# A change to a kernel

A Trainium2 kernel in Tile. Each change is traced through the code before it is run; then its result is given, and at the end why.

## The inputs

From the reference program:

~~~python
D_MODEL = 1024
BATCH = 1
SEQ = 512
DEPTH = 2
DA_HEADS = 4
DA_QK_DIM = 64
DA_V_DIM = 2 * DA_QK_DIM
DA_ROT_DIM = DA_QK_DIM // 4
ROPE_THETA = 500000.0
Q_BLOCK = 128
RET_HEADS = 4
RET_QK_DIM = 32
RET_V_DIM = 2 * RET_QK_DIM
RET_THETA = 10000.0
RET_CHUNK = 128
POOL_GROUPS = 4
POOL_DIM = 64
POOL_WINDOWS = (2, 4, 8, 16)
DA_WIDTH = DA_HEADS * DA_V_DIM
RET_WIDTH = RET_HEADS * RET_V_DIM
POOL_WIDTH = POOL_GROUPS * POOL_DIM
MIX_WIDTH = DA_WIDTH + RET_WIDTH + POOL_WIDTH
SPLIT_SIZES = (DA_HEADS * 2 * DA_QK_DIM, DA_HEADS * 2 * DA_QK_DIM, DA_WIDTH,
               RET_HEADS * RET_QK_DIM, RET_HEADS * RET_QK_DIM, RET_WIDTH, RET_WIDTH,
               POOL_WIDTH)
IN_WIDTH = 2560
D_FF = 2816
CONV_WIDTH = 3
EPS = 1e-6
HEAD_DIM = 64
N_HEADS_TOTAL = D_MODEL // HEAD_DIM
N_SB_HEADS = N_HEADS_TOTAL // 4
DIL_GROUPS = ((128, 1), (512, 4), (2048, 16))
N_DIL_GROUPS = len(DIL_GROUPS)
HEADS_PER_GROUP = (N_HEADS_TOTAL - N_SB_HEADS) // N_DIL_GROUPS
def setup_inputs(seed=0):
    out = dict(first_inputs(seed))
    for name, value in second_inputs(seed + 1).items():
        if name != "x":
            out[name + "_2"] = value
    return out
def setup_inputs(seed=0):
    import zlib
    import numpy as np
    out = dict(_drawn_inputs(seed))
    spreads = {}
    factors = {'norm_ffn1_2': 4.159, 'norm_mix_2': 3.731, 'norm_ffn2_2': 4.237}
    for name, (base, spread) in spreads.items():
        noise = np.random.default_rng([zlib.crc32(name.encode()), seed]).standard_normal(out[name].shape)
        drawn = base * np.exp(spread * noise) if base else spread * noise
        out[name] = __import__('jax').numpy.asarray(drawn.astype(out[name].dtype))
    for name, factor in factors.items():
        out[name] = (out[name] * factor).astype(out[name].dtype)
    return out
~~~

## The kernel

This version passes the check below. Parts that the changes do not touch are left out, as marked.

~~~python
import math
from contextlib import ExitStack
import ml_dtypes
import numpy as np
import concourse.bass as bass
import concourse.tile as tile
from concourse import mybir
from concourse._compat import with_exitstack
F32 = mybir.dt.float32
F32R = mybir.dt.float32r
BF = mybir.dt.bfloat16
AF = mybir.ActivationFunctionType
OP = mybir.AluOpType
AX = mybir.AxisListType.X
L = 2
D = 1024
T = 512
NT = T // 128
KD = D // 128
FF = 2816
KF = FF // 128
EPS = 1e-6
NEG = -1e30
CHUNK = 1024
MM3 = 640
STAGES = [(kind, l) for l in range(L) for kind in ("mix1", "mlp1")]
STAGES += [(kind, l) for l in range(L) for kind in ("ffn1", "mix2", "ffn2")]
MIX_ORDER = (4, 5, 0, 1, 2, 6, 7, 3)
N_CHUNKS = {"mix1": 20 + 8, "mlp1": 2 * KF + KF, "ffn1": 3 * KF, "ffn2": 3 * KF, "mix2": 40 + 4 + 8}
class Stream:
    def __init__(self, nc, raw_pool, split_pool, n_raw, n_split):
        self.nc, self.raw_pool, self.split_pool = nc, raw_pool, split_pool
        self.n_raw, self.n_split = n_raw, n_split
        self.specs, self.raw, self.parts = [], {}, {}
        self.loaded = self.split = self.taken = 0
        self.done = set()
        self.oldest = 0
    def load_ahead(self):
        while self.loaded < len(self.specs) and self.loaded - self.split < self.n_raw:
            t = self.raw_pool.tile([128, CHUNK], F32, name="wraw")
            self.nc.sync.dma_start(t, self.specs[self.loaded])
            self.raw[self.loaded] = t
            self.loaded += 1
    def split_ahead(self):
        while self.split < len(self.specs) and self.split - self.oldest < self.n_split:
            self.load_ahead()
            t = self.raw.pop(self.split)
            hi = self.split_pool.tile([128, CHUNK], F32R, name="whi")
            lo = self.split_pool.tile([128, CHUNK], F32R, name="wlo")
            self.nc.scalar.activation(hi, t, AF.Copy)
            self.nc.vector.tensor_sub(lo, t, hi.bitcast(F32))
            self.parts[self.split] = (hi, lo)
            self.split += 1
            self.load_ahead()
    def take(self):
        i = self.taken
        self.taken += 1
        self.split_ahead()
        return i, self.parts[i]
    def release(self, i):
        self.done.add(i)
        del self.parts[i]
        while self.oldest in self.done:
            self.done.remove(self.oldest)
            self.oldest += 1
        self.split_ahead()
class Background:
    def __init__(self):
        self.work, self.credit = [], 0.0
class Block:
    def __init__(self, tc, ctx, a, out):
        self.tc, self.nc, self.a, self.out = tc, tc.nc, a, out
        pool = lambda name, bufs=1, **kw: ctx.enter_context(tc.tile_pool(name=name, bufs=bufs, **kw))
# ... lines 74 to 87 left out
    def tick(self, ns):
        self.clock += ns
        while self.pending and self.pending[0][0] <= self.clock:
            self.pending.pop(0)[2]()
        self.run_soon()
        for b in (self.bg, self.side):
            b.credit += ns
            while b.work and b.credit > 0:
                b.credit -= self.step(b)
            if not b.work:
                b.credit = min(b.credit, 0.0)
    @staticmethod
    def step(b):
        try:
            return next(b.work[0])
        except StopIteration:
            b.work.pop(0)
            return 0.0
    def after(self, ns, f):
        self.soon.append((self.clock + ns, f))
    def run_soon(self, always=False):
        while self.soon and (always or self.soon[0][0] <= self.clock):
            self.soon.pop(0)[1]()
    def until(self, ready):
        self.forced = True
        while not ready():
            self.run_soon(True)
            for b in (self.bg, self.side):
                if b.work:
                    self.step(b)
        self.forced = False
    def drain(self):
        self.until(lambda: not self.bg.work and not self.side.work)
    def bank(self, tag, name):
        return self.psum.tile([128, 512], F32, name=name, tag=tag)
    def flip(self):
        self.dense_tag = "b" if self.dense_tag == "a" else "a"
    def split_to(self, hi, lo, src):
        self.nc.scalar.activation(hi, src, AF.Copy)
        self.nc.vector.tensor_sub(lo, src, hi.bitcast(F32))
    def rstd(self, out, ss, n):
        w = ss.shape[-1]
        self.nc.gpsimd.tensor_scalar(out, ss, 1.0 / n, EPS, op0=OP.mult, op1=OP.add)
        self.nc.gpsimd.tensor_tensor(out, out, self.mhalf[:, :w], op=OP.pow)
    def load_gain(self, src):
        g = self.gains.tile([128, D], F32, name="gain")
        self.nc.sync.dma_start(g, bass.AP(tensor=src.tensor, offset=src.offset, ap=[[0, 128], [1, D]]))
        return g
    def mm3a(self, ps, w, h, first, last):
        mm = self.nc.tensor.matmul
        mm(ps, w[0], h[0], start=first, stop=False)
        mm(ps, w[0], h[1], start=False, stop=False)
        mm(ps, w[1], h[0], start=False, stop=last)
    def mm3b(self, ps, h, w, first, last):
        mm = self.nc.tensor.matmul
        mm(ps, h[0], w[0], start=first, stop=False)
        mm(ps, h[0], w[1], start=False, stop=False)
        mm(ps, h[1], w[0], start=False, stop=last)
    def square_sum(self, acc, src, scale=1.0):
        s = self.sq.tile([128, 512], BF, name="sqs")
        self.nc.scalar.activation(s, src, AF.Square, scale=scale, accum_out=acc)
    def x_ready(self, t, n, ss):
        self.square_sum(ss[:, n:n + 1], self.X[:, t, n * 512:(n + 1) * 512])
    def new_h(self):
        self.H = (self.keep.tile([128, KD, T], F32R, name="h_hi"), self.keep.tile([128, KD, T], F32R, name="h_lo"))
    def x_rstd(self, ss):
        r = self.small.tile([128, 2], F32, name="rs")
        self.nc.gpsimd.tensor_add(r[:, 0:1], ss[:, 0:1], ss[:, 1:2])
        self.rstd(r[:, 1:2], r[:, 0:1], D)
        return r[:, 1:2]
    def scaled_rows(self, t, r, gain):
        parts = []
        for n in range(2):
            xn = self.small.tile([128, 512], F32, name="xn", bufs=4)
            self.nc.vector.scalar_tensor_tensor(xn, self.X[:, t, n * 512:(n + 1) * 512], r,
                                                gain[:, n * 512:(n + 1) * 512], op0=OP.mult, op1=OP.mult)
            parts.append(xn)
        return parts
    def to_h(self, t, parts, tag):
        nc = self.nc
        for n in range(2):
            p = self.psum.tile([128, 4, 128], F32, name="ph", tag=tag)
            for j in range(4):
                nc.tensor.transpose(p[:, j, :], parts[n][:, j * 128:(j + 1) * 128], self.ident)
            hi = self.H[0][:, 4 * n:4 * n + 4, t * 128:(t + 1) * 128]
            lo = self.H[1][:, 4 * n:4 * n + 4, t * 128:(t + 1) * 128]
            self.split_to(hi, lo, p)
    def later(self, ns, t, f):
        self.pending.append((self.clock + ns, t, f))
        self.pending.sort(key=lambda x: x[0])
    def flush(self, t):
        while True:
            i = next((i for i, x in enumerate(self.pending) if x[1] <= t), None)
            if i is None:
                return
            self.pending.pop(i)[2]()
    def fm(self, evacs, halves=False):
        tag = self.dense_tag
        blocks = []
        n = self.n_half if halves else 0
        if halves and n < len(evacs):
            self.fm(evacs[:n], True)
            return self.fm(evacs[n:])
        groups = [evacs] if halves else [[e] for e in evacs]
        for group in groups:
            got = []
            for e in group:
                if not halves:
                    got.append((self.st.take(), self.bank(tag, "pa"), e))
            if halves:
                for h in range(2):
                    self.flush(2 * h + 1)
                    for j, e in enumerate(group):
                        if h == 0:
                            got.append((self.st.take(), self.bank(tag, "pa"), e))
                        (i, w), ps, _ = got[j]
                        c = slice(h * 256, (h + 1) * 256)
                        self.fm_block(ps, w, c, 256)
                        if h == 1:
                            self.st.release(i)
                            got[j][2](ps)
            else:
                for (i, w), ps, e in got:
                    self.fm_block(ps, w, slice(0, 512), 512)
                    e(ps)
                    self.st.release(i)
    def fm_block(self, ps, w, c, n):
        for k in range(KD):
            wk = [x[:, k * 128:(k + 1) * 128] for x in w]
            self.mm3a(ps[:, c], wk, [x[:, k, c] for x in self.H], k == 0, k == KD - 1)
            self.tick(MM3 * n / 512)
    def tm(self, nk, width, rows, evac, tag, tail=0, opens=False):
        per = CHUNK // width
        n_chunks = nk // per
        head = max(0, n_chunks - tail)
        ps = [self.psum.tile([128, width], F32, name="pb", tag=tag) for _ in range(NT)]
        def one(w, k, t):
            j = k % per
            wk = [x[:, j * width:(j + 1) * width] for x in w]
            self.mm3b(ps[t], rows(k, t), wk, k == 0, k == nk - 1)
            self.tick(MM3 * width / 512)
        for c in range(head):
            i, w = self.st.take()
            for k in range(c * per, (c + 1) * per):
                for t in range(NT):
                    one(w, k, t)
            self.st.release(i)
        if head == n_chunks:
            for t in range(NT):
                evac(t, ps[t])
            return
        got = []
        for t in range(NT):
            if opens:
                self.flush(max(self.opened, t))
            for c in range(n_chunks - head):
                if t == 0:
                    got.append(self.st.take())
                i, w = got[c]
                for k in range((head + c) * per, (head + c + 1) * per):
                    one(w, k, t)
                if t == NT - 1:
                    self.st.release(i)
            evac(t, ps[t])
    def finish(self, nk, rows, gain, scale=None, post=None, final=False):
# ... lines 253 to 256 left out
        ss = [self.small.tile([128, 2], F32, name=f"ss{t}", tag="ss", bufs=8) for t in range(NT)]
        if post is not None:
            y0 = [None] * NT
            ys = [self.small.tile([128, 4], F32, name=f"ys{t}", tag="ss", bufs=8) for t in range(NT)]
        def part0(t, ps):
            if post is None:
                x = self.X[:, t, :512]
                nc.vector.scalar_tensor_tensor(x, ps, scale, x, op0=OP.mult, op1=OP.add)
                self.x_ready(t, 0, ss[t])
            else:
                y0[t] = ps
                self.square_sum(ys[t][:, 0:1], ps)
                nc.vector.tensor_mul(ps, ps, post[:, :512])
        def part1(t, ps):
# ... lines 271 to 278 left out
            def add():
                nc.vector.tensor_mul(ps, ps, post[:, 512:])
                for n, src in ((0, y0[t]), (1, ps)):
                    x = self.X[:, t, n * 512:(n + 1) * 512]
                    nc.vector.scalar_tensor_tensor(x, src, ys[t][:, 3:4], x, op0=OP.mult, op1=OP.add)
                def sums():
                    self.x_ready(t, 0, ss[t])
                    normed(t)
                self.later(1900, t, sums)
            self.later(1200, t, add)
        def normed(t):
            self.x_ready(t, 1, ss[t])
            r = self.x_rstd(ss[t])
            def rows_of_h():
                parts = self.scaled_rows(t, r, gain)
                if final:
                    for n in range(2):
                        nc.sync.dma_start(self.out[0, t * 128:(t + 1) * 128, n * 512:(n + 1) * 512], parts[n])
                else:
                    inside = t < (2 if post is not None else NT - 1)
                    self.later(1800 if inside else math.inf, t, lambda: self.to_h(t, parts, first))
            self.later(2300, t, rows_of_h)
# ... lines 301 to 303 left out
        self.tm(nk, 512, rows, part1, last, tail=3 if post is None else 4)
# ... lines 305 to 308 left out
    def begin(self, gain):
# ... lines 310 to 319 left out
        def sums(t):
            ss = self.small.tile([128, 2], F32, name="ss", tag="ss", bufs=8)
            for n in range(2):
                self.x_ready(t, n, ss)
            r[t] = self.x_rstd(ss)
        def scaled(t):
            rows[t] = self.scaled_rows(t, r[t], gain)
        def chain(t):
            sums(t)
            scaled(t)
        def turn(t):
            self.to_h(t, rows.pop(t), "b")
            if t == 1:
                self.st.n_split, self.opened = n_split, 1
# ... lines 334 to 344 left out
    def mlp(self, conv, next_gain, final, post=None):
        nc = self.nc
        hid = (self.phase.tile([128, KF, T], F32R, name="hid_hi"), self.phase.tile([128, KF, T], F32R, name="hid_lo"))
        acts = {}
        def put(f, h):
            nc.scalar.activation(hid[0][:, f], h, AF.Copy)
            nc.vector.tensor_sub(hid[1][:, f], h, hid[0][:, f].bitcast(F32))
        def swiglu(i, ps):
            f, up = divmod(i, 2)
            if not up:
                g = self.phase.tile([128, 512], F32, name="act", bufs=3)
                nc.scalar.activation(g, ps, AF.Silu)
                acts[f] = g
            else:
                g = acts.pop(f)
                nc.vector.tensor_mul(g, g, ps)
                put(f, g)
        def conv_gelu(i, ps):
            f, val = divmod(i, 2)
            cw, cb = conv
            c = self.phase.tile([128, 512], F32, name="cv", tag="act", bufs=3)
# ... lines 366 to 382 left out
    def mlp1(self, l, next_gain, final):
        nc, a = self.nc, self.a
        cw = self.phase.tile([128, 3, 2 * KF], F32, name="cw")
        cb = self.phase.tile([128, 2 * KF + 12], F32, name="cb")[:, :2 * KF]
        nc.sync.dma_start(cw, a["conv_w"][l])
        nc.sync.dma_start(cb, a["conv_b"][l])
        post = a["norm_mlp_post"][l]
        self.mlp((cw, cb), next_gain, final, post)
    def ffn(self, l, next_gain, final):
        self.mlp(None, next_gain, final)
    def scratch(self, name):
        return self.phase.tile([128, 512], F32, name=name, tag="scr", bufs=self.n_scr)
    def spare(self, name):
        return self.small.tile([128, 512], F32, name=name, tag="xn", bufs=4)
    def rope(self, out, ps, mask, cos, sin):
        nc = self.nc
        sh = self.scratch("sh")
        nc.vector.stream_shuffle(sh, ps, mask)
        nc.vector.tensor_mul(out, ps, cos)
        nc.gpsimd.tensor_mul(sh, sh, sin)
        nc.gpsimd.tensor_add(out, out, sh)
    ROPE16 = [i ^ 8 if i < 16 else i for i in range(32)]
    ROPE32 = [i ^ 16 for i in range(32)]
    def fm_parts(self, tag, bufs):
        return [self.phase.tile([128, T], F32R, name=f"{tag}_{s}", tag=tag, bufs=bufs) for s in ("hi", "lo")]
    def other_tag(self):
        self.bg_tag = "b" if self.dense_tag == "a" else "a"
    def load_masks(self, n):
        consts = BF_CONSTS[:n]
        w = sum(n for _, n in consts)
        t = self.phase.tile([128, w], BF, name="masks")
        self.nc.gpsimd.dma_start(t, self.a["c_bf"][:, :w])
        at = 0
        for name, width in consts:
            setattr(self, name, t[:, at:at + width])
            at += width
        return t
    def mix1(self, l, next_gain, final):
        nc, a, ph = self.nc, self.a, self.phase
# ... lines 422 to 425 left out
        rope_da = ph.tile([128, 2, T], F32, name="rope_da")
# ... lines 427 to 431 left out
        v_da = ph.tile([128, NT, 512], F32, name="v_da")
        vg = ph.tile([128, NT, 512], F32, name="vg")
        mix = {None: None}
        self.mix_tiles = [self.fm_parts("mix", 16)]
        small = ph.tile([128, 56], F32, name="small")
        cols, lam, share = small[:, :8], small[:, 8:16], small[:, 16:50].rearrange("p (c n) -> p c n", c=2)
        load(cols, a["mix_cols"][l])
        pw = ph.tile([128, 2, 128], F32, name="pw")
        rope_q, rope_k = [], []
        def late_loads():
            load = nc.gpsimd.dma_start
            self.load_masks(3)
            for src, tabs in (("c_rope_rq", rope_q), ("c_rope_rk", rope_k)):
                for j in range(2):
                    tabs.append(self.spare(src[2:] + str(j)))
                    load(tabs[j], a[src][:, j])
            nc.gpsimd.memset(pw, 0.0)
            for s in range(2):
                p = slice(64 * s, 64 * s + 64)
                load(pw[p, :, p], a["pool_w"][l, p])
            load(share, a["c_share"])
        post = a["norm_mix_post"][l]
        neglam = lam[:, 5:6]
        def lambdas():
            nc.vector.tensor_mul(lams[:, 0], lams[:, 0], lams[:, 1])
            nc.vector.tensor_mul(lams[:, 2], lams[:, 2], lams[:, 3])
            nc.vector.reduce_sum(lam[:, 0:1], lams[:, 0], axis=AX)
            nc.vector.reduce_sum(lam[:, 1:2], lams[:, 2], axis=AX)
            nc.scalar.activation(lam[:, 2:4], lam[:, 0:2], AF.Exp)
            nc.vector.tensor_sub(lam[:, 4:5], lam[:, 3:4], lam[:, 2:3])
            nc.vector.tensor_scalar(lam[:, 5:6], lam[:, 4:5], -lam_init, None, op0=OP.add)
            nc.vector.tensor_scalar(cols[:, 0:1], cols[:, 0:1], 1.0 - lam_init, None, op0=OP.mult)
        fm, u = {}, {}
        new_fm = lambda name, dt=F32: ph.tile([128, T], dt, name="fm" + name, tag="fm", bufs=10)
        def to_fm(name, mask, tab):
            def evac(ps):
                fm[name] = new_fm(name)
                self.rope(fm[name], ps, mask, *tab)
            return evac
        def to_parts(name, free):
            def evac(ps):
                raw = self.scratch("raw")
                self.rope(raw, ps, self.ROPE16, *rope_da)
                def split():
                    self.until(lambda: free in mix)
                    fm[name] = new_fm(name + "h", F32R), new_fm(name + "l", F32R)
                    self.split_to(*fm[name], raw)
                    fm[name, "at"] = self.clock
                self.after(4500, split)
            return evac
        def to_u(c):
            def evac(ps):
                self.until(lambda: ("scored", 1) in mix)
                u[c] = new_fm(f"u{c}")
                nc.scalar.activation(u[c], ps, AF.Copy)
            return evac
        def to_tm(dst):
            def evac(t, ps):
                nc.scalar.activation(dst[:, t], ps, AF.Copy)
            return evac
# ... lines 492 to 495 left out
        def to_vg(t, ps):
            nc.scalar.activation(vg[:, t, :256], ps[:, :256], AF.Copy)
            nc.scalar.activation(vg[:, t, 256:], ps[:, 256:], AF.Silu)
        self.tm(KD, 512, h_rows, to_vg, dense, tail=4, opens=True)
        late_loads()
        lambdas()
        self.tm(KD, 512, h_rows, to_tm(v_da), dense, tail=1)
# ... lines 503 to 511 left out
        def rows(k, t):
            k = MIX_ORDER[k]
            self.until(lambda: k in mix)
            return [x[:, t * 128:(t + 1) * 128] for x in mix[k]]
        self.finish(KD, rows, next_gain, post=post, final=final)
    def new_mix(self):
        return self.mix_tiles.pop() if self.mix_tiles else self.fm_parts("mix", 16)
    def diff_attention(self, fm, v, neglam, gcol, mix):
        nc = self.nc
        units = [(h, t) for h in range(4) for t in range(NT)]
        raw, e, at, rec, o, oms = {}, {}, {}, {}, {}, {}
        def scores(h, t):
            n = 128 * (t + 1)
            q, k = fm[f"q{h}"], fm[f"k{h}"]
            if t == 0:
                rec[h] = self.small.tile([128, NT, 2], F32, name="rec", bufs=4)
            st = self.small.tile([128, 8], F32, name="st")
# ... lines 529 to 547 left out
        def weigh(h, t):
            n = 128 * (t + 1)
            es, st = raw.pop((h, t))
            r = rec[h][:, t]
            nc.vector.reciprocal(r, st[:, 4:6])
            nc.vector.scalar_tensor_tensor(st[:, 6:7], r[:, 1:2], st[:, 4:5], neglam, op0=OP.mult, op1=OP.mult)
            x0, x1 = es[0][1], es[1][1]
            nc.vector.scalar_tensor_tensor(x0[:, :n], x1[:, :n], st[:, 6:7], x0[:, :n], op0=OP.mult, op1=OP.add)
            e[h, t] = x0
        def turn(h, t):
            n = 128 * (t + 1)
            x = e.pop((h, t))
            ps = self.bank(self.bg_tag, "pat")
            for b in range(t + 1):
                nc.tensor.transpose(ps[:, b * 128:(b + 1) * 128], x[:, b * 128:(b + 1) * 128], self.ident)
            y = self.scratch("at")
            nc.scalar.activation(y[:, :n], ps[:, :n], AF.Copy)
            at[h, t] = y
        def values(h, t):
            y = at.pop((h, t))
            if t == 0:
                o[h] = self.psum.tile([128, NT, 128], F32, name="po", tag=self.bg_tag)
                oms[h] = self.small.tile([128, 3, NT], F32, name="oms")
# ... lines 571 to 573 left out
            s = self.sq.tile([128, 512], BF, name="sqs")
# ... lines 575 to 578 left out
        def norm(h):
            m = oms.pop(h)
            nc.vector.tensor_mul(m[:, 2], m[:, 1], rec[h][:, :, 0])
            x = self.scratch("on").rearrange("p (t d) -> p t d", t=NT)
            nc.vector.tensor_mul(x, o.pop(h), m[:, 2, :, None].to_broadcast([128, NT, 128]))
            return x
        def store(h, x):
            ps = self.bank(self.bg_tag, "pot")
            for t in range(NT):
                nc.tensor.transpose(ps[:, t * 128:(t + 1) * 128], x[:, t], self.ident)
            mix[h] = self.new_mix()
            self.split_scaled(mix[h], ps, gcol)
# ... lines 591 to 612 left out
    def split_scaled(self, dst, ps, col):
        nc = self.nc
        nc.scalar.activation(dst[0], ps, AF.Identity, bias=0.0, scale=col)
        nc.vector.scalar_tensor_tensor(dst[1], ps, col, dst[0].bitcast(F32), op0=OP.mult, op1=OP.subtract)
    def retention(self, fm, vg, gcols, mix):
        nc = self.nc
        mm = nc.tensor.matmul
# ... lines 620 to 623 left out
        ps = self.bank(self.bg_tag, "pkt")
# ... lines 625 to 629 left out
        for h in range(4):
            p = slice(32 * h, 32 * h + 32)
            ps = self.psum.tile([128, NT, 128], F32, name="prs", tag=self.bg_tag)
# ... lines 633 to 640 left out
        for t in range(NT - 1):
            pst = self.psum.tile([128, 4, 64], F32, name="pst", tag=self.bg_tag)
            mm(pst, kt[:, t * 128:(t + 1) * 128], vg[:, t, :256], start=True, stop=True)
            x = self.phase.tile([128, 4, 64], F32, name="state", bufs=3)
# ... lines 645 to 653 left out
        xs = []
        for j in range(2):
            o = self.psum.tile([128, 2, 4, 64], F32, name="pr", tag=self.bg_tag)
            for t in (2 * j, 2 * j + 1):
# ... lines 658 to 660 left out
                if t > 0:
                    mm(o[:, t % 2], q[:, t * 128:(t + 1) * 128], state[t - 1], start=False, stop=True,
                       skip_group_check=True)
            ps = o.rearrange("p t h d -> p (t h) d")
            st = self.small.tile([128, 4, 8], F32, name="rst", bufs=2)
            nc.vector.reduce_sum(st[:, 0], ps, axis=AX, negate=True)
            nc.vector.tensor_scalar(st[:, 1], st[:, 0], 1.0 / 64, None, op0=OP.mult)
            x = self.scratch("rc").rearrange("p (g d) -> p g d", g=8)
            nc.vector.tensor_add(x, ps, st[:, 1, :, None].to_broadcast([128, 8, 64]))
            s = self.scratch("rsq").rearrange("p (g d) -> p g d", g=8)
            nc.gpsimd.tensor_mul(s, x, x)
            nc.vector.reduce_sum(st[:, 2], s, axis=AX)
            self.rstd(st[:, 3], st[:, 2], 64)
            nc.gpsimd.tensor_mul(s.rearrange("p (t h) d -> p t (h d)", t=2), x.rearrange("p (t h) d -> p t (h d)", t=2),
                                 sg[:, 2 * j:2 * j + 2])
            y = self.scratch("rn").rearrange("p (g d) -> p g d", g=8)
            nc.gpsimd.tensor_mul(y, s, st[:, 3, :, None].to_broadcast([128, 8, 64]))
            xs.append(y)
            if j == 1:
                mix["ret"] = True
            yield 2500
        yield 5000
        for c in range(2):
            ps = self.bank(self.bg_tag, "prt")
            for t in range(NT):
                src = xs[t // 2][:, 4 * (t % 2) + 2 * c:4 * (t % 2) + 2 * c + 2]
                nc.tensor.transpose(ps[:, t * 128:(t + 1) * 128], src.rearrange("p h d -> p (h d)"), self.ident)
            parts = self.new_mix()
            self.split_scaled(parts, ps, gcols[:, c:c + 1])
            mix[4 + c] = parts
            yield 1000
    def pooling(self, u, share, pw, gcols, mix):
        nc = self.nc
        upper = slice(64, 128)
        pooled = {}
        for c in (1, 0):
            x = u[c]
            for n in (1, 2, 4, 8)[:2 + 2 * c]:
                last = n == 2 * 4 ** c
                p = upper if last else slice(0, 128)
                y = self.scratch("pl")
                if last:
                    nc.scalar.activation(y[:64], x[:64], AF.Copy)
                nc.vector.tensor_copy(y[p, :n], x[p, :n])
                nc.gpsimd.tensor_add(y[p, n:], x[p, n:], x[p, :T - n])
# ... lines 706 to 713 left out
        for c in (1, 0):
            ps = self.bank(self.bg_tag, "ppy")
            nc.tensor.matmul(ps, pw[:, c], pooled[c], start=True, stop=True)
            parts = self.new_mix()
# ... lines 718 to 720 left out
    def mix2(self, l, next_gain, final):
        nc, a, ph = self.nc, self.a, self.phase
        self.n_scr = 9
        load = nc.gpsimd.dma_start
        masks = self.load_masks(len(BF_CONSTS))
        self.window_kq3 = masks[:, 384:768]
        self.other_tag()
        tri = ph.tile([128, 2, 128], F32R, name="tri")
        x = self.scratch("ld_tri")[:, :256].rearrange("p (a b) -> p a b", a=2)
        load(x, a["c_tri"])
        nc.vector.tensor_copy(tri, x)
        self.neg_tri, self.neg_ones = tri[:, 0], tri[:, 1]
        rope = ph.tile([128, 2, T], F32, name="rope")
        load(rope, a["c_rope16"])
        nc.scalar.preload_act_table_set("natural_log_exp_and_others")
        v = ph.tile([128, NT, 6, 3, 64], F32, name="v")
        nc.gpsimd.memset(v[:, :, :, 1], 1.0)
        v_sb = ph.tile([128, NT, 256], F32, name="v_sb")
        fm = {}
        new_fm = lambda name, dt=F32: ph.tile([128, T], dt, name="fm" + name, tag="fm", bufs=24)
        self.two = lambda name: (new_fm(name + "h", F32R), new_fm(name + "l", F32R))
        def dil(name):
            g = int(name[1]) // 2
            turned = lambda x: x.rearrange("p (i r) -> p i r", r=4) if g else x
            grouped = lambda x: x.rearrange("p (r i) -> p i r", r=4) if g else x
            def evac(ps):
                raw = new_fm("raw")
                self.rope(raw, ps, self.ROPE16, rope[:, 0], rope[:, 1])
                def split():
                    parts = self.two(name)
                    self.split_to(*[grouped(x) for x in parts], turned(raw))
                    fm[name] = parts
                    fm["at"] = self.clock
                self.after(5500, split)
            return evac
        def gate(j):
            def evac(ps):
                fm[f"g{j}"] = new_fm("g")
                nc.scalar.activation(fm[f"g{j}"], ps, AF.Sigmoid)
                for n in range(3 * (j - 12), 3 * (j - 11)):
                    nc.scalar.activation(fm[f"g{n}"], fm[f"g{n}"], AF.Sigmoid)
            return evac
        def plain(name, scale):
            def evac(ps):
                fm[name] = new_fm(name)
                nc.scalar.activation(fm[name], ps, AF.Copy, scale=scale)
            return evac
        def v_rows(g):
            def rows(k, t):
                return [self.tokens(x[:, k], g, t) for x in self.H]
            return rows
        def heads(ps):
            return ps.rearrange("p (a b d) -> p a b d", b=2, d=64)
        def to_v0_vsb(t, ps):
            nc.scalar.activation(v[:, t, 0:2, 0::2], heads(ps[:, :256]), AF.Copy)
            nc.scalar.activation(v_sb[:, t], ps[:, 256:], AF.Copy)
            fm["v", t] = True
        def to_v12(t, ps):
            nc.scalar.activation(v[:, t, 2:6, 0::2], heads(ps), AF.Copy)
            fm["w", t] = True
        o_dil, o_sb = {}, {}
        tag = self.dense_tag
        self.fm([plain("sq0", 0.125), plain("sk0", 1.0), plain("sq1", 0.125), plain("sk1", 1.0)], halves=True)
        self.bg.work.append(self.stick(fm, v_sb, o_sb))
        self.tm(KD, 512, v_rows(0), to_v0_vsb, tag, tail=1)
        self.fm([dil(n) for n in ("q0", "q2", "q4", "k0", "k2", "k4")])
        self.bg.work.append(self.dilated(0, fm, v, o_dil))
        self.tm(KD, 512, v_rows(1), to_v12, tag, tail=1)
        self.fm([dil(n) for n in ("q1", "q3", "q5", "k1", "k3", "k5")])
        self.bg.work.append(self.dilated(1, fm, v, o_dil))
        self.fm([plain(f"g{j}", 1.0) for j in range(12)])
        self.drain()
        self.fm([gate(j) for j in range(12, 16)])
        y, sums = [], []
        def split_sum():
            y.append(self.two("y"))
            self.split_to(*y[-1], sums.pop(0))
        for c in range(4):
            i, w = self.st.take()
            for j in range(2):
                n = 2 * c + j
                acc = []
                for s, src in enumerate((o_dil, o_sb)):
                    ps = self.bank(tag, "pp")
                    for k in range(2):
                        q = ((j * 2 + s) * 2 + k) * 128
                        self.mm3a(ps, [x[:, q:q + 128] for x in w], src[k], k == 0, k == 1)
                    g = fm.pop(f"g{8 * s + n}")
                    nc.vector.tensor_mul(g, g, ps)
                    acc.append(g)
                nc.gpsimd.tensor_add(acc[0], acc[0], acc[1])
                sums.append(acc[0])
                if n > 0:
                    split_sum()
# ... lines 815 to 817 left out
        rows = lambda k, t: [x[:, t * 128:(t + 1) * 128] for x in y[k]]
        self.finish(KD, rows, next_gain, scale=1.0, final=final)
    @staticmethod
    def tokens(x, g, t):
        return x[:, t::4] if g else x[:, t * 128:(t + 1) * 128]
    def dilated(self, half, fm, v, o_dil):
        nc = self.nc
        mm = lambda out, lhsT, rhs, start=True, stop=True: nc.tensor.matmul(out, lhsT, rhs, start=start, stop=stop,
                                                                            skip_group_check=True)
        names = [f"{a}{2 * g + half}" for a in "qk" for g in range(3)]
        rows = [slice(64 * s, 64 * s + 64) for s in range(2)]
        pair = self.window_kq[:, None, :].to_broadcast([128, 2, 256])
        while any(n not in fm for n in names):
# ... lines 831 to 833 left out
        mx = [self.small.tile([128, 3, 4], F32, name="mx", bufs=2) for _ in range(2)]
        def scored(ps, g, key, query):
            q, k = fm[f"q{2 * g + half}"], fm[f"k{2 * g + half}"]
            for j, (a, b) in enumerate(((0, 0), (0, 1), (1, 0))):
                for s, p in enumerate(rows):
                    mm(ps[s], k[a][p, key], q[b][p, query], j == 0, j == 2)
        def near(i):
            ps = [self.bank(self.bg_tag, "pst") for _ in rows]
            for b in (2 * i, 2 * i + 1):
                n = min(256, T - b * 128)
                at = (b % 2) * 256
                scored([x[:, at:at + n] for x in ps], 0, slice(b * 128, (b + 1) * 128), slice(b * 128, b * 128 + n))
            xs = []
            for s in range(2):
                x = self.scratch("es")
                if i == 0:
                    f = lambda a: a.rearrange("p (a b) -> p a b", a=2)
                    nc.vector.tensor_add(f(x), f(ps[s]), pair)
                else:
                    nc.vector.tensor_add(x[:, :384], ps[s][:, :384], self.window_kq3)
                xs.append(x)
            return xs
        def far(g, mask):
            ps = [self.psum.tile([128, 4, 128], F32, name="pst", tag=self.bg_tag) for _ in rows]
            for t in range(NT):
                c = slice(t * 128, (t + 1) * 128)
                scored([x[:, t] for x in ps], g, c, c)
            xs = []
            for s in range(2):
                x = self.scratch("es").rearrange("p (t i) -> p t i", t=4)
                nc.vector.tensor_add(x, ps[s], mask[:, None, :].to_broadcast([128, 4, 128]))
                xs.append(x)
            return xs
        def turned(blocks):
            ps = self.bank(self.bg_tag, "pm")
            for i, x in enumerate(blocks):
                nc.tensor.transpose(ps[:, i * 128:(i + 1) * 128], x, self.ident)
            return ps
        def far_max(s, g, x):
            ps = turned([x[:, t] for t in range(NT)])
            nc.vector.reduce_max(mx[s][:, g], ps.rearrange("p (t i) -> p t i", t=4), axis=AX)
        def maxima(s, g):
            ps = self.bank(self.bg_tag, "pmt")
            for t in range(NT):
                nc.tensor.transpose(self.tokens(ps, g, t), mx[s][:, g, t:t + 1].to_broadcast([128, 128]), self.ident)
            return ps
# ... lines 880 to 894 left out
        m = [self.spare("m") for _ in range(2)]
        of = lambda s, b, i: (x0 if b < 2 else x3)[s][:, (b % 2) * 256 + i * 128:(b % 2) * 256 + (i + 1) * 128]
        for s in range(2):
            ps = turned([of(s, 0, 1), of(s, 1, 0), of(s, 1, 1), of(s, 2, 0)])
# ... lines 899 to 903 left out
        for s in range(2):
            nc.scalar.activation(m[s], maxima(s, 1), AF.Copy)
        yield 1800
        for s in range(2):
            nc.vector.tensor_max(m[s], m[s], maxima(s, 0))
        yield 900
        tiles = []
        for s in range(2):
            mt = m[s].rearrange("p (i t) -> p t i", t=4)
            tiles.append([])
            for g, x in ((1, x1[s]), (2, x2[s])):
                nc.vector.tensor_sub(x, x, mt)
                nc.scalar.activation(x, x, AF.Exp, scale=0.125)
                tiles[s].append([(x[:, t], t, g, None) for t in range(NT)])
            for x, bs in ((x0[s], (0, 1)), (x3[s], (2, 3))):
                n = 0
                tiles[s].append([])
                for b in bs:
                    w = min(256, T - b * 128)
                    nc.vector.tensor_sub(x[:, n:n + w], x[:, n:n + w], m[s][:, b * 128:b * 128 + w])
                    tiles[s][-1].append((x[:, n:n + w], b, 0, slice(b * 128, b * 128 + w)))
                    n += w
                nc.scalar.activation(x[:, :n], x[:, :n], AF.Exp, scale=0.125)
            yield 2500
        while ("w", NT - 1) not in fm:
            yield 300
        den, num = self.spare("den"), self.spare("num")
        for s, p in enumerate(rows):
            po = self.bank(self.bg_tag, "pod")
            for i, tile_ in enumerate(tiles[s]):
                for j, (x, t, g, cols) in enumerate(tile_):
                    one = v[:, t, 2 * g + half, s:s + 2].rearrange("p a d -> p (a d)")
                    dst = po[:, cols] if g == 0 else self.tokens(po, g, t)
                    mm(dst, one, x, i == j == 0, True)
                yield 900
            nc.vector.tensor_copy(den[p], po[rows[1 - s]])
            nc.scalar.activation(num[p], po[p], AF.Copy)
            yield 600
        nc.vector.reciprocal(den, den)
        nc.vector.tensor_mul(num, num, den)
        o_dil[half] = self.two("od")
        self.split_to(*o_dil[half], num)
        yield 3500
    def stick(self, fm, v, o_sb):
        nc = self.nc
        mm = lambda out, lhsT, rhs, first: nc.tensor.matmul(out, lhsT, rhs, start=first, stop=True,
                                                            skip_group_check=True)
        part = lambda: self.phase.tile([128, T], F32R, name="ab", tag="scr", bufs=self.n_scr)
        def split(xs):
            got = []
            for x in xs:
                n = x.shape[-1]
                hi = part()
                nc.scalar.activation(hi[:, :n], x, AF.Copy)
                got.append((hi[:, :n], hi[:, n:2 * n] if 2 * n <= T else part()[:, :n]))
            yield 1300
            for x, (hi, lo) in zip(xs, got):
                nc.vector.tensor_sub(lo, x, hi.bitcast(F32))
            return got
        def stacked(h, wait):
            c, s = divmod(h, 2)
            p, other = slice(64 * s, 64 * s + 64), slice(64 - 64 * s, 128 - 64 * s)
            q, k = fm[f"sq{c}"][p], fm[f"sk{c}"][p]
            qh, ql, both = part(), part(), part()
            for to in (p, other):
                nc.scalar.activation(qh[to], q, AF.Copy)
            nc.scalar.activation(both[p], k, AF.Copy)
            yield wait
            for to in (p, other):
                nc.vector.tensor_sub(ql[to], q, qh[p].bitcast(F32))
            nc.vector.tensor_sub(both[other], k, both[p].bitcast(F32))
            return both, (qh, ql)
        ready = yield from stacked(0, 1500)
        yield 2500
        for h in range(4):
            c, s = divmod(h, 2)
            p = slice(64 * s, 64 * s + 64)
            k, qs = ready
            banks = [self.bank(self.bg_tag, "pz") for _ in range(3)]
            z = [banks[0], banks[1][:, :384], banks[2][:, :256], banks[2][:, 256:384]]
            for b in range(NT):
                mm(z[b][:, :128], self.ident_bf, self.strict_kq, b < 3)
                for q in qs:
                    mm(z[b], k[:, b * 128:(b + 1) * 128], q[:, b * 128:], False)
            x0, x1, x2 = [self.spare(f"sp{i}") for i in range(3)]
            sp = [x0, x1[:, :384], x2[:, :256], x1[:, 384:]]
            yield 700
            for b in range(NT):
                x = sp[b]
                nc.scalar.activation(x, z[b], AF.Abs)
                nc.scalar.activation(x, x, AF.Exp, scale=-1.0)
                nc.scalar.activation(x, x, AF.Ln, bias=1.0)
                yield 1200
                nc.vector.scalar_tensor_tensor(x, z[b], 0.0, x, op0=OP.max, op1=OP.add)
            yield 600
            parts = yield from split([sp[0], x1, sp[2]])
            parts.append([x[:, 384:] for x in parts[1]])
            parts[1] = [x[:, :384] for x in parts[1]]
            nc.vector.tensor_add(sp[2][:, 128:], sp[2][:, 128:], sp[3])
            nc.vector.tensor_add(sp[1][:, 128:], sp[1][:, 128:], sp[2])
            yield 1300
            past = yield from split([sp[1], sp[2]])
            yield 1300
            for b in range(NT):
                for x in parts[b]:
                    mm(z[b], self.neg_tri, x, False)
            for x in parts[3]:
                mm(z[2][:, 128:], self.neg_ones, x, False)
            yield 1000
            for b in range(2):
                for x in past[b]:
                    mm(z[b][:, 128:], self.neg_ones, x, False)
            w = []
            for b in range(NT):
                n = T - 128 * b
                x = self.scratch("sw")
                nc.scalar.activation(x[:, :n], z[b], AF.Exp)
                w.append(x[:, :n])
            yield 1500
            if h < 3:
                ready = yield from stacked(h + 1, 1500)
            yield 1500
            while ("v", NT - 1) not in fm:
                yield 300
            if s == 0:
                po = self.bank(self.bg_tag, "pos")
            for b in range(NT):
                mm(po[p, b * 128:], v[:, b, h * 64:(h + 1) * 64], w[b], b == 0)
            if s == 1:
                o_sb[c] = self.two("os")
                self.split_to(*o_sb[c], po)
            yield 1000
GAIN = {"mix1": "norm_mix_pre", "mlp1": "norm_mlp_pre", "ffn1": "norm_ffn1_2", "mix2": "norm_mix_2", "ffn2": "norm_ffn2_2"}
@with_exitstack
def body(ctx, tc, a, out, stages):
    nc = tc.nc
    B = Block(tc, ctx, a, out)
    for kind, l in stages:
        B.st.specs += [a["w_" + kind][l, i] for i in range(N_CHUNKS[kind])]
    B.ident = B.const.tile([128, 128], F32, name="ident")
    nc.sync.dma_start(B.ident, a["c_ident"])
    B.mhalf = B.const.tile([128, 32], F32, name="mhalf")
    nc.vector.memset(B.mhalf, -0.5)
    B.X = B.const.tile([128, NT, D], F32, name="X")
    gains = [a[GAIN[kind]][l] for kind, l in stages] + [a["norm_final_2"]]
    B.begin(gains[0])
    for i, (kind, l) in enumerate(stages):
        with tc.tile_pool(name=f"ph{i}", bufs=1) as B.phase:
            f = B.ffn if kind in ("ffn1", "ffn2") else getattr(B, kind)
            f(l, gains[i + 1], i == len(stages) - 1)
BF_CONSTS = [("ident_bf", 128), ("causal_qk", 128), ("keep_kq", 128), ("window_kq", 256), ("causal_kq", 128),
             ("resid_kq", 128), ("strict_kq", 128)]
def constants():
# ... lines 1057 to 1068 left out
    def rope(head, rot, theta):
# ... lines 1070 to 1075 left out
        for p in range(128):
            d = p % head
            if d < rot:
                tab[p, 0] = cos[d % half]
                tab[p, 1] = -sin[d % half] if d < half else sin[d % half]
        return tab.astype(np.float32)
    c["c_rope16"] = rope(64, 16, 500000.0)
# ... lines 1083 to 1087 left out
    share = np.zeros((128, 2, 17))
    for g, w in enumerate((2, 4, 8, 16)):
        share[64 * (g % 2):64 * (g % 2) + 64, g // 2] = 1.0 / np.minimum(np.arange(1, 18), w)
    c["c_share"] = share.astype(np.float32)
    return c
def tiles_a(w):
    n = w.shape[2] // 128
    return w.reshape(L, KD, 128, n, 128).transpose(0, 3, 2, 1, 4).reshape(L, n, 128, CHUNK)
def tiles_b(w, width):
    per = CHUNK // width
    k, n = w.shape[1] // (128 * per), w.shape[2] // width
    return w.reshape(L, k, per, 128, n, width).transpose(0, 4, 1, 3, 2, 5).reshape(L, n * k, 128, CHUNK)
def arrange(inp):
# ... lines 1101 to 1106 left out
    pair = lambda h: [fa[:, h:h + 1], fa[:, 4 + h:5 + h]]
    order = [tiles_b(w[:, :, 1792:2304], 512), tiles_b(w[:, :, 1024:1536], 512)]
    order += pair(0) + [fa[:, 12:14]] + pair(1) + pair(2) + pair(3) + [fa[:, 19:20], fa[:, 18:19]]
    w_out = inp["w_out"].reshape(L, KD, 128, D)[:, MIX_ORDER].reshape(L, D, D)
    a["w_mix1"] = np.concatenate(order + [tiles_b(w_out, 512)], axis=1)
    def pairs(g, u):
        return np.stack([tiles_a(g), tiles_a(u)], axis=2).reshape(L, 2 * KF, 128, CHUNK)
    up = inp["w_up"]
    a["w_mlp1"] = np.concatenate([pairs(up[:, :, :FF], up[:, :, FF:]), tiles_b(inp["w_down"], 512)], axis=1)
    for n in ("1", "2"):
        a["w_ffn" + n] = np.concatenate([pairs(inp[f"ffn{n}_w_gate_2"], inp[f"ffn{n}_w_up_2"]),
                                         tiles_b(inp[f"ffn{n}_w_down_2"], 512)], axis=1)
    w = inp["w_in_2"]
    fa, order = tiles_a(w), []
    take = lambda n: order.append(fa[:, n:n + 1])
    for n in (18, 20, 19, 21):
        take(n)
    order.append(tiles_b(np.concatenate([w[:, :, 1536:1792], w[:, :, 2816:3072]], axis=2), 512))
    for n in (0, 2, 4, 6, 8, 10):
        take(n)
    order.append(tiles_b(w[:, :, 1792:2304], 512))
    for n in (1, 3, 5, 7, 9, 11):
        take(n)
    for n in range(24, 40):
        take(n)
    both = np.stack([inp["w_proj_dil_2"], inp["w_proj_sb_2"]], axis=1).reshape(L, 2, 2, 128, 4, 2, 128)
    order.append(both.transpose(0, 4, 3, 5, 1, 2, 6).reshape(L, 4, 128, CHUNK))
    a["w_mix2"] = np.concatenate(order + [tiles_b(inp["w_out_2"], 512)], axis=1)
    cw = inp["conv_w"].reshape(L, 3, 2, KF, 128).transpose(0, 4, 1, 3, 2)
    a["conv_w"] = np.ascontiguousarray(cw).reshape(L, 128, 3, 2 * KF)
    cb = inp["conv_b"].reshape(L, 2, KF, 128).transpose(0, 3, 2, 1)
    a["conv_b"] = np.ascontiguousarray(cb).reshape(L, 128, 2 * KF)
    cols = np.zeros((L, 128, 8), np.float32)
# ... lines 1140 to 1147 left out
def kernel(**inputs):
    import concourse.bacc as bacc
    from concourse.bass_utils import run_bass_kernel_spmd
    arrays = arrange({k: np.asarray(v) for k, v in inputs.items()})
    nc = bacc.Bacc("TRN2", target_bir_lowering=False, num_devices=1)
    a = {name: nc.dram_tensor(name, x.shape, mybir.dt.from_np(x.dtype), kind="ExternalInput").ap()
         for name, x in arrays.items()}
    out = nc.dram_tensor("out", (1, T, D), F32, kind="ExternalOutput").ap()
    with tile.TileContext(nc) as tc:
        body(tc, a, out, STAGES)
    r = run_bass_kernel_spmd(nc, [arrays], core_ids=[0])
    return r.results[0]["out"]
~~~

## The check

Each version is built for the chip and then run in the instruction-level simulator with its race detector on. The run must end, and the outputs must be finite and agree with the reference within bounds. A version can fail by a data race, a semaphore race, a deadlock, NaN or inf, wrong values, a read of memory that it has not written, or a refusal by the build. The simulator fills memory that was never written with NaN and refuses most reads of bytes that still belong to an earlier tile. Tile gives a tile its slot at its first write; tiles of one tag take their slots in the order in which the code first writes them, while other ready work may be reordered; a deadlock over slots is found when the kernel is built.

## Change 1, to the kernel above

~~~diff
--- before.py
+++ after.py
@@ -735,9 +735,10 @@
         nc.scalar.preload_act_table_set("natural_log_exp_and_others")
         v = ph.tile([128, NT, 6, 3, 64], F32, name="v")
         nc.gpsimd.memset(v[:, :, :, 1], 1.0)
-        v_sb = ph.tile([128, NT, 256], F32, name="v_sb")
+        v_sb = {}
         fm = {}
         new_fm = lambda name, dt=F32: ph.tile([128, T], dt, name="fm" + name, tag="fm", bufs=24)
+        self.two_sums = lambda: new_fm("sums")
         self.two = lambda name: (new_fm(name + "h", F32R), new_fm(name + "l", F32R))
         def dil(name):
             g = int(name[1]) // 2
@@ -773,7 +774,11 @@
             return ps.rearrange("p (a b d) -> p a b d", b=2, d=64)
         def to_v0_vsb(t, ps):
             nc.scalar.activation(v[:, t, 0:2, 0::2], heads(ps[:, :256]), AF.Copy)
-            nc.scalar.activation(v_sb[:, t], ps[:, 256:], AF.Copy)
+            x = new_fm("vs", F32R).rearrange("p (h a d) -> p h a d", h=4, a=2)
+            src = ps[:, 256:].rearrange("p (h d) -> p h d", h=4)
+            nc.scalar.activation(x[:, :, 0], src, AF.Copy)
+            nc.vector.tensor_sub(x[:, :, 1], src, x[:, :, 0].bitcast(F32))
+            v_sb[t] = x
             fm["v", t] = True
         def to_v12(t, ps):
             nc.scalar.activation(v[:, t, 2:6, 0::2], heads(ps), AF.Copy)
@@ -1003,7 +1008,7 @@
             nc.vector.tensor_add(sp[1][:, 128:], sp[1][:, 128:], sp[2])
             yield 1300
             past = yield from split([sp[1], sp[2]])
-            yield 1300
+            yield 2200
             for b in range(NT):
                 for x in parts[b]:
                     mm(z[b], self.neg_tri, x, False)
@@ -1013,26 +1018,42 @@
             for b in range(2):
                 for x in past[b]:
                     mm(z[b][:, 128:], self.neg_ones, x, False)
-            w = []
+            xs = [self.scratch("sw") for _ in range(3)]
+            w = [xs[0], xs[1][:, :384], xs[2][:, :256], xs[1][:, 384:]]
             for b in range(NT):
-                n = T - 128 * b
-                x = self.scratch("sw")
-                nc.scalar.activation(x[:, :n], z[b], AF.Exp)
-                w.append(x[:, :n])
+                nc.scalar.activation(w[b], z[b], AF.Exp)
+            yield 1300
+            hi, lo = [part() for _ in range(3)], [part() for _ in range(2)]
+            lo.append(hi[2][:, 256:])
+            for i, n in enumerate((512, 512, 256)):
+                nc.scalar.activation(hi[i][:, :n], xs[i][:, :n], AF.Copy)
             yield 1500
-            if h < 3:
-                ready = yield from stacked(h + 1, 1500)
+            for i, n in enumerate((512, 512, 256)):
+                nc.vector.tensor_sub(lo[i], xs[i][:, :n], hi[i][:, :n].bitcast(F32))
+            w = [[x[0], x[1][:, :384], x[2][:, :256], x[1][:, 384:]] for x in (hi, lo)]
             yield 1500
             while ("v", NT - 1) not in fm:
                 yield 300
+            po = self.bank(self.bg_tag, "pos")
+            for b in range(NT):
+                both = v[b][:, h].rearrange("p a d -> p (a d)")
+                for i in range(2):
+                    mm(po[:, b * 128:], both, w[i][b], i == b == 0)
+            if h < 3:
+                ready = yield from stacked(h + 1, 1300)
+            else:
+                yield 700
             if s == 0:
-                po = self.bank(self.bg_tag, "pos")
-            for b in range(NT):
-                mm(po[p, b * 128:], v[:, b, h * 64:(h + 1) * 64], w[b], b == 0)
+                sums = self.two_sums()
+            other = slice(64 - 64 * s, 128 - 64 * s)
+            nc.scalar.activation(sums[p], po[other], AF.Copy)
+            yield 700
+            nc.vector.tensor_add(sums[p], sums[p], po[p])
             if s == 1:
+                yield 700
                 o_sb[c] = self.two("os")
-                self.split_to(*o_sb[c], po)
-            yield 1000
+                self.split_to(*o_sb[c], sums)
+            yield 700
 GAIN = {"mix1": "norm_mix_pre", "mlp1": "norm_mlp_pre", "ffn1": "norm_ffn1_2", "mix2": "norm_mix_2", "ffn2": "norm_ffn2_2"}
 @with_exitstack
 def body(ctx, tc, a, out, stages):
~~~

### Trace

**1. The hunks.**
- Hunk 1: the `v_sb` tile (4·256·4 = 4096 B per partition) becomes a dict. `self.two_sums` is new and takes one [128,512] F32 tile of tag "fm" (bufs=24).
- Hunk 2: `to_v0_vsb` writes one "fm" tile per t, viewed [128,4,2,64] F32R, high part in a=0 and low part in a=1.
- Hunk 3: a yield goes from 1300 to 2200.
- Hunk 4: the weights use three "scr" tiles, and five more hold their F32R halves. `po` becomes one PSUM bank per head, with 128 output rows. The halves are added into `sums`, which is split into `o_sb[c]`. `stacked(h + 1)` moves after the value matmuls.

**2. Names and shapes of `v_sb`.** 512 = 4·2·64, so the rearrange fits. `src` is [128,4,64], matching `x[:, :, 0]`. The subtraction has one PSUM input (`src`) and one SBUF input, which VectorE allows. The reads of that bank come from instructions that Tile orders. `fm["v", t] = True` follows `v_sb[t] = x`, and `stick` spins on `("v", NT - 1)`, so all four dict entries exist before `v[b][:, h]`. That slice is [128,2,64] and flattens to 128 contiguous columns: 0–63 high, 64–127 low.

**3. Are all weight bytes written?** `w = [xs[0], xs[1][:, :384], xs[2][:, :256], xs[1][:, 384:]]` has widths 512, 384, 256, 128, equal to those of `z[b]`. The four Exps therefore fill `xs[0]`, all of `xs[1]`, and `xs[2][:, :256]`. The high copies read 512, 512, 256. `lo[2]` is `hi[2][:, 256:]`, 256 wide, and the third subtraction writes it from `hi[2][:, :256]` without overlap. The rebuilt `w` takes `x[2][:, :256]`, exactly the written half in both lists. No unwritten byte is read.

**4. The product and its flags.** `mm(po[:, b * 128:], both, w[i][b], i == b == 0)`: the first trip (b=0, i=0) starts and covers all 512 columns and 128 rows. b=0, i=1 adds; b=1 adds to columns 128–511; b=3 adds 128 columns at 384. By the Trainium skill's PSUM rule, `first_mm` clears the bits of the bank in every written quadrant, and later writes accumulate; here one group owns the bank. Rows 0–63 hold v_hi·(w_hi+w_lo), rows 64–127 v_lo·(w_hi+w_lo). Both operands are F32R. Their sum is the full product, at least as many terms as the three-product scheme elsewhere.

**5. The fold into `sums`.** s=0: rows 0–63 of `sums` get `po[64:128]`, then `po[0:64]` is added. s=1: rows 64–127 get `po[0:64]`, then `po[64:128]` is added. The add has one PSUM input. Partition-shifted copies exist in `den[p]` and in `qh[to]`; both start at 0 or 64. `sums` is made at s=0 and persists in the generator until s=1, so all 128 rows are written before `split_to`.

**6. PSUM slots.** A head takes three "pz" banks and later one "pos". Formerly "pos" spanned two heads. Now its last access comes before the next head's "pz" writes, except that nothing of it is held over. Demand falls.

**7. Does tag "scr" (n_scr = 9) overflow?** `split` of 512, 512, 256 takes 2+2+1 = 5 tiles; the second, 384 and 256, takes 2+1 = 3: eight live until the `neg_tri`/`neg_ones` matmuls. Those are emitted before the first "sw" write. Then xs 3 + hi 3 + lo 2 = 8, and the last reader of all eight is emitted before `stacked` writes its three. A dense `rope` can put "sh" in between: nine, and its readers follow at once. `stacked`'s tiles die at the next `z` matmuls, before `split`. The tag holds.

**8. Does tag "fm" (24) overflow? Time base.** Let 0 be the append of `stick`. The `tm` of v takes 8·4·640 = 20480; each dil block 5120. So first dil ends at 51200, second `tm` at 71680, second dil at 102400, twelve gates at 163840. `stick`: head 0 starts at 4000. Yields to the `po` matmuls are 700+4800+600+1300+1300+1300+2200+1000+1300+1500+1500 = 17500. `po` comes at 21500, `sums` at 22800, end 24200. Head 1: `po` 41700, os 44400, end 45100. Head 2: `po` 62600, sums 63900, end 65300. Head 3: `po` 82800, os 84900, end 85600.

**9. "fm" early and middle.** sq0/sk0 are last read in `stacked(1)`, about 22800; sq1/sk1 in `stacked(3)`, about 63900. Near 57000 the live set is sq1, sk1 (2), vs (4), os (2), at most 12 dil parts and one or two raws: at most 22. At 71680: 12 + os 2 + vs 4 + sums 1 = 19. Raws at 76800 and 81920 make 21. The split due at 82300 adds two: 23, then its raw goes: 22. At the tick after 82800 the four vs tiles meet their last reader: 18. os adds two and `sums` goes: 19. The margin is held.

**10. "fm" after `stick`.** `dilated(0)` now begins near 85600, about 12000 later than before. With no q/k released the count would be 21 after the split near 87500, peak 24 near 92700, and 26 only after about 97700. The score steps between are left out, as is the wait after `any(n not in fm ...)`. Should they be late, would there be a cycle? The score steps read existing q/k and write "es" scratch and PSUM; they need no new "fm" slot, and `o_dil` takes its slots only at the end. The data of the blocked write is not needed by the scoring. No cycle follows from printed lines.

**11. "fm" at the end.** After `drain`, live are 16 gates + os 4 + od 4 = 24; vs and `sums` are gone by then. `y` comes only after gate tiles are popped at n=0 and n=1. It fits exactly.

**12. Remaining hunks.** The larger yield only alters emission order. `stacked(h + 1)` still precedes the next `k, qs = ready`, and at h=3 the else branch skips it. SBUF shrinks by 4096 B since "fm" and "scr" keep their counts.

**13. Weighing.** No certain fault appears. The riskiest access is the extra "fm" load from vs and `sums` with a later `dilated(0)`; the count of 23 at 82300 and the release at the `po` matmuls of head 3 close its printed part, leaving only the unseen score timing. The version is expected to pass, with a slot deadlock as the main alternative.

Verdict before the run: it passes the check (chance of passing: 85 in 100).

### Result

The version passed the check.

## Why change 1 passed

A near version deadlocked:

~~~text
DeadlockException: Deadlock detected!
Tile fmq3l_12806 (needed by I-12808, InstTensorTensor from kernel.py::127) is waiting for a slot of tag 'fm' of pool 'ph5' (bufs=24); all of that tag's slots are held by fmk0h_12542, fmk0l_12543, fmk2h_12625, fmk2l_12626, fmk4h_12681, fmk4l_12682, fmosh_12304, fmosl_12305, fmq0h_12361, fmq0l_12362, fmq1h_12741, fmq1l_12742, fmq2h_12419, fmq2l_12420, fmq3h_12805, fmq4h_12472, fmq4l_12473, fmraw_12725, fmraw_12789, fmsums_12582, fmvs_11928, fmvs_11938, fmvs_11958, fmvs_11985.
[cut]
~~~

From that version to this one:

~~~diff
--- before.py
+++ after.py
@@ -789,7 +789,7 @@
         self.bg.work.append(self.stick(fm, v_sb, o_sb))
         self.tm(KD, 512, v_rows(0), to_v0_vsb, tag, tail=1)
-        self.tm(KD, 512, v_rows(1), to_v12, tag, tail=1)
         self.fm([dil(n) for n in ("q0", "q2", "q4", "k0", "k2", "k4")])
         self.bg.work.append(self.dilated(0, fm, v, o_dil))
+        self.tm(KD, 512, v_rows(1), to_v12, tag, tail=1)
         self.fm([dil(n) for n in ("q1", "q3", "q5", "k1", "k3", "k5")])
         self.bg.work.append(self.dilated(1, fm, v, o_dil))
@@ -962,5 +962,5 @@
                 nc.scalar.activation(hi[:, :n], x, AF.Copy)
                 got.append((hi[:, :n], hi[:, n:2 * n] if 2 * n <= T else part()[:, :n]))
-            yield 1800
+            yield 1300
             for x, (hi, lo) in zip(xs, got):
                 nc.vector.tensor_sub(lo, x, hi.bitcast(F32))
@@ -1007,7 +1007,7 @@
             nc.vector.tensor_add(sp[2][:, 128:], sp[2][:, 128:], sp[3])
             nc.vector.tensor_add(sp[1][:, 128:], sp[1][:, 128:], sp[2])
-            yield 2500
+            yield 1300
             past = yield from split([sp[1], sp[2]])
-            yield 2000
+            yield 2200
             for b in range(NT):
                 for x in parts[b]:
@@ -1144,7 +1144,7 @@
         take(n)
     order.append(tiles_b(np.concatenate([w[:, :, 1536:1792], w[:, :, 2816:3072]], axis=2), 512))
-    order.append(tiles_b(w[:, :, 1792:2304], 512))
     for n in (0, 2, 4, 6, 8, 10):
         take(n)
+    order.append(tiles_b(w[:, :, 1792:2304], 512))
     for n in (1, 3, 5, 7, 9, 11):
         take(n)
~~~

The weak place is tag "fm" with `bufs=24`. Four "vs" tiles live until head 3's `mm(po[:, b * 128:], both, w[i][b], i == b == 0)`, and "sums" lives until its split. The printed yields total 17500 per head up to those matmuls, so head 3's come about 82800 after `stick` is queued. The q3 split falls due near 87420, when the "vs" tiles are already released.

In the near version each head waits 500 + 1200 + 500 − 200 = 2000 more. Head 3's matmuls therefore come near 90800, after that split. Count there: 12 even parts, 2 of os, 1 sums, 4 vs, 2 of q1, 2 raws, and q3h make 24. `fmq3l_12806` is the twenty-fifth, and the message lists exactly those holders.

Moving `v_rows(1)` leaves the second `dil` group at 71680 in both versions, so by this count the yields decide; no run separates the two.

The deciding rule is the message's: a first write waits for a slot, and the build refuses a wait that cannot end. What closes the cycle is cut. The printed lines do not show it either: the next rope, k1's, is emitted near 92160, after head 3's matmuls near 90800, so its "sh" comes behind their "scr" tiles and cannot hold them up.

On a chip. No chip run of this version is shown, and a pass in the simulator leaves that open.

The trace in hindsight. The forecast was right. Steps 8 and 9 decided it: the recount gives the same 82800, 23 tiles at the q1 split due at 82300, then 18 once the "vs" tiles go. 

Step 10 rested on left-out scoring lines and a guess. Its argument that the releasing work needs "no new "fm" slot" does not exclude a cycle: head 3's value matmuls need none either, yet the near version deadlocked. The result settles that doubt for this schedule only.

Step 11 skips the twelve plain gates before `drain`, where release also depends on unseen steps; the pass closes that for the build.

To carry over. When a change adds long-lived tiles to a shared tag and alters the yields of the generator that last reads them, compute the time of that last read and count the tag's live tiles at each later split due before it.
